# A change to a kernel

A Trainium2 kernel in Tile. Each change is traced through the code before it is run; then its result is given, and at the end why.

## The inputs

From the reference program:

~~~python
D_MODEL = 2048
BATCH = 1
SEQ = 256
DEPTH = 2
HEAD_DIM = 128
ROT_DIM = HEAD_DIM // 4
ROPE_THETA = 500000.0
NORM_EPS = 1e-6
D_FF = 4 * D_MODEL
D_PLE = 256
N_A_LAYERS = DEPTH // 2
N_B_LAYERS = DEPTH - N_A_LAYERS
QBLOCK = 128
NEG_INF = -1e30
FORCE_SCORE = 1e9
TINY = 1e-20
DILATED_GROUPS = ((128, 1), (512, 4), (2048, 16))
HEADS_PER_GROUP_A = D_MODEL // (2 * HEAD_DIM)
NSA_HEADS = D_MODEL // HEAD_DIM
NSA_KV_GROUPS = 4
CMP_LEN = 32
CMP_STRIDE = 16
CMP_HIDDEN = 2 * HEAD_DIM
SLC_LEN = 64
SLC_TOP_N = 16
WIN_LEN = 512
N_NSA_BRANCH = 3
kernel_name = "yoco_dilated_nsa_hybrid"
_drawn_inputs = setup_inputs
def setup_inputs(seed: int = 0) -> dict:
    key = jax.random.key(seed)
    ks = jax.random.split(key, 24)
    f32 = jnp.float32
    def nrm(k, shape, fan_in, scale=1.0):
        return jax.random.normal(k, shape, f32) * (scale * fan_in ** -0.5)
    def gain(k, shape):
        return 1.0 + 0.02 * jax.random.normal(k, shape, f32)
    GA = len(DILATED_GROUPS)
    a_in_cols = 3 * GA * HEADS_PER_GROUP_A * HEAD_DIM
    a_out_rows = HEADS_PER_GROUP_A * HEAD_DIM
    b_q_cols = NSA_HEADS * HEAD_DIM + N_NSA_BRANCH * NSA_HEADS
    kv_cols = 6 * NSA_KV_GROUPS * HEAD_DIM
    return {
        "x": jax.random.normal(ks[0], (BATCH, SEQ, D_MODEL), f32),
        "p": jax.random.normal(ks[1], (DEPTH, BATCH, SEQ, D_PLE), f32),
        "a_w_in": nrm(ks[2], (N_A_LAYERS, D_MODEL, a_in_cols), D_MODEL),
        "a_w_out": nrm(ks[3], (N_A_LAYERS, a_out_rows, D_MODEL), a_out_rows),
        "b_w_qg": nrm(ks[4], (N_B_LAYERS, D_MODEL, b_q_cols), D_MODEL),
        "b_w_out": nrm(ks[5], (N_B_LAYERS, NSA_HEADS * HEAD_DIM, D_MODEL), NSA_HEADS * HEAD_DIM),
        "kv_norm_g": gain(ks[6], (D_MODEL,)),
        "w_kv_shared": nrm(ks[7], (D_MODEL, kv_cols), D_MODEL),
        "cmp_pe_k": 0.1 * jax.random.normal(ks[8], (CMP_LEN, HEAD_DIM), f32),
        "cmp_w1_k": nrm(ks[9], (CMP_LEN * HEAD_DIM, CMP_HIDDEN), CMP_LEN * HEAD_DIM),
        "cmp_w2_k": nrm(ks[10], (CMP_HIDDEN, HEAD_DIM), CMP_HIDDEN, 2.0),
        "cmp_pe_v": 0.1 * jax.random.normal(ks[11], (CMP_LEN, HEAD_DIM), f32),
        "cmp_w1_v": nrm(ks[12], (CMP_LEN * HEAD_DIM, CMP_HIDDEN), CMP_LEN * HEAD_DIM),
        "cmp_w2_v": nrm(ks[13], (CMP_HIDDEN, HEAD_DIM), CMP_HIDDEN, 2.0),
        "attn_norm_g": gain(ks[14], (DEPTH, D_MODEL)),
        "mlp_norm_g": gain(ks[15], (DEPTH, D_MODEL)),
        "mlp_w1": nrm(ks[16], (DEPTH, D_MODEL, D_FF), D_MODEL),
        "mlp_w2": nrm(ks[17], (DEPTH, D_FF, D_MODEL), D_FF, 0.5),
        "ple_norm_g": gain(ks[18], (DEPTH, D_MODEL)),
        "ple_w_gate": nrm(ks[19], (DEPTH, D_MODEL, D_MODEL), D_MODEL),
        "ple_w_proj": nrm(ks[20], (DEPTH, D_PLE, D_MODEL), D_PLE, 0.5),
        "final_norm_g": gain(ks[21], (D_MODEL,)),
    }
def setup_inputs(seed=0):
    import zlib
    import numpy as np
    out = dict(_drawn_inputs(seed))
    spreads = {}
    factors = {'kv_norm_g': 6.148,
     'cmp_pe_k': 4.098,
     'attn_norm_g': 6.448,
     'mlp_norm_g': 3.634,
     'ple_norm_g': 64.0,
     'final_norm_g': 7.596,
     'cmp_pe_v': 8.0}
    for name, (base, spread) in spreads.items():
        noise = np.random.default_rng([zlib.crc32(name.encode()), seed]).standard_normal(out[name].shape)
        drawn = base * np.exp(spread * noise) if base else spread * noise
        out[name] = __import__('jax').numpy.asarray(drawn.astype(out[name].dtype))
    for name, factor in factors.items():
        out[name] = (out[name] * factor).astype(out[name].dtype)
    return out
~~~

## The kernel

This version passes the check below. Parts that the changes do not touch are left out, as marked.

~~~python
import math
from contextlib import ExitStack
import numpy as np
import concourse.bass as bass
import concourse.tile as tile
from concourse import mybir
from concourse._compat import with_exitstack
F32 = mybir.dt.float32
F32R = mybir.dt.float32r
AF = mybir.ActivationFunctionType
ALU = mybir.AluOpType
P = 128
D = 2048
T = 256
KT = D // P
DH = 128
EPS = 1e-6
SCALE = DH ** -0.5
NEG = -1e30
TINY = 1e-20
HA = 8
NGA = 3
HB = 16
GB = 4
NFB = 4
CH = 1024
ROPE_SWAP = [(j + 16) % 32 for j in range(32)]
WARM_UP = 9
UNIT_AHEAD = (0, 1, 2, 4, 5)
DMA_AHEAD = 7
SPLIT_AHEAD = 3
RAW_BUFS, HI_BUFS, LO_BUFS = 4, 6, 5
G_ATTN, G_MLP, G_PLE, G_KV, G_FIN = 0, 2, 4, 6, 7
def f32(ap):
    return ap.bitcast(F32)
def halved(ap):
    return ap.rearrange("p (h a s) -> p a h s", h=2, s=2)
def plain(ap):
    return ap.rearrange("p (a h s) -> p a h s", h=2, s=2)
class Program:
    def __init__(self):
        self.steps, self.active, self.waiting, self.after = [], [], [], []
    def op(self, fn):
        self.steps.append((None, fn))
    def chunk(self, src, fn):
        self.steps.append((src, fn))
    def collect(self, fn):
        kept, self.steps = self.steps, []
        fn()
        got, self.steps = self.steps, kept
        return got
    def advance(self):
        started, self.waiting = self.waiting, []
        going = []
        for g in self.active + started:
            try:
                (self.after if next(g) == "tensor" else going).append(g)
            except StopIteration:
                pass
        self.active = going
    def finish_tensor(self):
        after, self.after = self.after, []
        for g in after:
            self.begin(g)
    def until(self, cond):
        for _ in range(100):
            if cond():
                return
            self.advance()
            self.finish_tensor()
        raise RuntimeError("a step waits for what no earlier step makes")
    def begin(self, g):
        try:
            next(g)
            self.active.append(g)
        except StopIteration:
            pass
    def run(self, load, copy, sub):
        srcs = [s for s, _ in self.steps if s is not None]
        raw, hi, lo = {}, {}, {}
        loaded = at = copied = subbed = 0
        for src, fn in self.steps:
            if src is None:
                g = fn()
                if g is not None:
# ... lines 86 to 90 left out
            ahead = max(0, min(SPLIT_AHEAD, at - KT // 2 + 2))
            while loaded < len(srcs) and loaded <= at + DMA_AHEAD:
                if loaded >= RAW_BUFS and loaded - RAW_BUFS >= subbed:
                    break
                raw[loaded] = load(loaded, srcs[loaded])
                loaded += 1
            while copied < loaded and copied <= at + ahead + (ahead > 0):
                hi[copied] = copy(copied, raw[copied])
                copied += 1
            while subbed < copied and subbed <= at + ahead:
                lo[subbed] = sub(subbed, raw.pop(subbed), hi[subbed])
                subbed += 1
            if not starting:
                self.advance()
            self.waiting += fn(hi.pop(at), lo.pop(at)) or []
            self.finish_tensor()
            at += 1
        self.until(lambda: not self.active and not self.waiting)
@with_exitstack
def kernel_body(ctx: ExitStack, tc: tile.TileContext, a: dict, out: bass.AP):
    nc = tc.nc
    ctx.enter_context(tc.manual_schedule())
    prog = Program()
    const = ctx.enter_context(tc.tile_pool(name="const", bufs=1))
    xpool = ctx.enter_context(tc.tile_pool(name="x", bufs=1))
    stat = ctx.enter_context(tc.tile_pool(name="stat", bufs=2))
    tmp = ctx.enter_context(tc.tile_pool(name="tmp", bufs=2))
    xap = ctx.enter_context(tc.tile_pool(name="xa", bufs=KT))
    wpool = ctx.enter_context(tc.tile_pool(name="w", bufs=4))
    pspool = ctx.enter_context(tc.tile_pool(name="ps", bufs=1, space=bass.MemoryType.PSUM))
    cur = {}
    def open_pool(key):
        es = ExitStack()
        cur[key] = es.enter_context(tc.tile_pool(name=key, reuse_waits="tile", bufs=1))
        cur[key + "/es"] = es
    def close_pool(key):
        cur.pop(key)
        cur.pop(key + "/es").close()
    def bank():
        return pspool.tile([P, 512], F32, tag="mm", name="mm", bufs=4)
    def banks2():
        return pspool.tile([P, 2, 512], F32, tag="at", name="at", bufs=2)
    gains = const.tile([P, 8, KT], F32, name="gains")
    xg0 = xpool.tile([P, 2 * T + KT], F32, name="x0")
    nc.scalar.dma_start(xg0, a["xg0"])
    xp = [xg0[:, :2 * T]] + [xpool.tile([P, 2 * T], F32, name=f"x{j}") for j in range(1, KT // 2)]
    x = [xp[k // 2][:, k % 2 * T:(k % 2 + 1) * T] for k in range(KT)]
    ones = const.tile([P, P], F32, name="ones")
    nc.vector.memset(ones, 1.0)
    ident = const.tile([P, P], F32, name="ident")
    ropeC = const.tile([32, T], F32, name="ropeC")
    ropeS = const.tile([32, T], F32, name="ropeS")
    pair = const.tile([P, 64], F32, name="pair")
    warm = const.tile([P, 1], F32, name="warm")
    nc.scalar.copy(warm, ones[:, :1])
    def gain(gi, k):
        return xg0[:, 2 * T + k:2 * T + k + 1] if gi == G_ATTN else gains[:, gi, k:k + 1]
    def load_x(j, order="xTA"):
        nc.sync.dma_start(xp[j], a[order][:, j * 2 * T:(j + 1) * 2 * T])
    def load(n, src):
        t = wpool.tile([P, CH], F32, tag="raw", name="raw", bufs=RAW_BUFS)
        for c in pieces(n) if n == 0 else [slice(0, CH)]:
            nc.sync.dma_start(t[:, c], src[:, c])
        if n < KT // 2 - 1:
            load_x(n + 1)
        return t
    def pieces(n):
        return [slice(0, CH // 2), slice(CH // 2, CH)] if n < 2 else [slice(0, CH)]
    def copy(n, t):
        hi = wpool.tile([P, CH], F32R, tag="hi", name="whi", bufs=HI_BUFS)
        for i, c in enumerate(pieces(n)):
            nc.scalar.copy(hi[:, c], t[:, c])
            if n == i == 0:
                early.append(split_hi(1, G_ATTN))
        return hi
    def sub(n, t, hi):
        lo = wpool.tile([P, CH], F32R, tag="lo", name="wlo", bufs=LO_BUFS)
        for i, c in enumerate(pieces(n)):
            nc.vector.tensor_sub(lo[:, c], t[:, c], f32(hi)[:, c])
            if n == i == 0:
                split_lo(early[0], 1, G_ATTN)
                x_a0[1] = early[0]
        return lo
    early = []
    class Norm:
        def __init__(self):
            self.acc, self.n, self.done, self.r = None, 0, 0, None
        def square(self, k, eng=None):
            s = stat.tile([P, T], F32, tag="acc", name="acc") if self.n == 0 else \
                tmp.tile([P, T], F32, tag="sq", name="sq", bufs=3)
            if self.n == 0:
                self.acc = s
            if eng is None:
                nc.scalar.activation(s, x[k], AF.Square)
            else:
                eng.tensor_mul(s, x[k], x[k])
            self.n += 1
            return s
        def add(self, s, eng=None):
            if s is not self.acc:
                (eng or nc.vector).tensor_add(self.acc, self.acc, s)
            self.done += 1
        def column(self, parts, ps=None):
            if ps is None:
                ps = banks2()[:, 0, :] if parity[0] else bank()
            for j in range(2):
                for i, p in enumerate(parts):
                    nc.tensor.matmul(ps[:, j:j + 1], p[:, j * P:(j + 1) * P], ones[:, :1],
                                     start=i == 0, stop=i == len(parts) - 1)
            return ps
        def root(self, ps):
            self.v, self.z = (stat.tile([P, 2], F32, tag=n, name=n, bufs=1) for n in ("sv", "sz"))
            nc.vector.tensor_scalar(self.v, ps[:, :2], 1.0 / D, EPS, op0=ALU.mult, op1=ALU.add)
            nc.scalar.activation(self.z, self.v, AF.Sqrt)
        def invert(self, diag=True):
            v, z = self.v, self.z
            y, r = (stat.tile([P, 2], F32, tag=n, name=n, bufs=b) for n, b in (("sy", 1), ("col", 2)))
            nc.vector.reciprocal(y, z)
            nc.vector.tensor_mul(z, y, y)
            nc.vector.scalar_tensor_tensor(z, z, -0.5, v, op0=ALU.mult, op1=ALU.mult)
            nc.vector.scalar_tensor_tensor(r, z, 1.5, y, op0=ALU.add, op1=ALU.mult)
            self.col = r
            if diag:
                self.diag = stat.tile([P, T], F32, tag="diag", name="diag", bufs=1)
                for j in range(2):
                    nc.vector.tensor_scalar_mul(self.diag[:, j * P:(j + 1) * P], ident, r[:, j:j + 1])
        def spread(self, ps):
            nc.tensor.matmul(ps[:, 128:128 + T], ones, self.diag, start=True, stop=True)
            return ps[:, 128:128 + T]
        def factor(self, roped=False):
            while self.done < KT:
                yield
            yield "tensor"
            ps = self.column([self.acc])
            yield
            self.root(ps)
            yield
            self.invert()
            yield "tensor"
            rp = self.spread(ps)
            yield
            r = stat.tile([P, T], F32, tag="sr", name="sr", bufs=1)
            nc.scalar.copy(r, rp)
            if roped:
                yield
                self.rc = stat.tile([P, T], F32, tag="rc", name="rc", bufs=1)
                self.rs = stat.tile([32, T], F32, tag="rs", name="rs", bufs=1)
                nc.vector.tensor_mul(self.rs, r[:32, :], ropeS)
                nc.vector.tensor_copy(self.rc, r)
                nc.vector.tensor_mul(self.rc[:32, :], r[:32, :], ropeC)
            self.r = r
        @property
        def rb(self):
            return self.r
    def split_hi(k, gi, eng=None):
        t = xap.tile([P, 2 * T], F32R, tag="xa", name="xa")
        if eng is None:
            nc.scalar.activation(t[:, :T], x[k], AF.Identity, scale=gain(gi, k))
        else:
            eng.tensor_scalar_mul(t[:, :T], x[k], gain(gi, k))
        return t
    def split_lo(t, k, gi):
        nc.vector.scalar_tensor_tensor(t[:, T:], x[k], gain(gi, k), f32(t[:, :T]),
                                       op0=ALU.mult, op1=ALU.subtract)
    def split_x(k, gi, to, eng=None):
        t = split_hi(k, gi, eng)
        yield
        split_lo(t, k, gi)
        to[k] = t
    def renorm(k, gi, to, norm):
        t = split_hi(k, gi)
        s = norm.square(k)
        yield
        split_lo(t, k, gi)
        to[k] = t
        norm.add(s)
    def have(acts, k):
        prog.until(lambda: acts[k] is not None)
        return acts[k]
    def mm_tiles(hi, lo, tiles, run=1):
        for n in range(0, len(tiles), run):
            for ps, col, rhs, first, last in tiles[n:n + run]:
                nc.tensor.matmul(ps, hi[:, col:col + P], rhs, start=first, stop=False)
            for ps, col, rhs, first, last in tiles[n:n + run]:
                nc.tensor.matmul(ps[:, :T], lo[:, col:col + P], rhs[:, :T], start=False, stop=last)
    def sum_halves(ps):
        s = tmp.tile([P, T], F32, tag="es", name="es", bufs=4)
        nc.scalar.copy(s, ps[:, :T])
        t = tmp.tile([P, T], F32, tag="et", name="et", bufs=7)
        nc.vector.tensor_add(t, ps[:, T:], s)
        return t
    parity = [0]
    def four_banks():
        parity[0] ^= 1
        if parity[0]:
            return [bank() for _ in range(4)]
        return [p[:, i, :] for p in (banks2(), banks2()) for i in range(2)]
    def delayed(g, n):
        for _ in range(n):
            yield
        yield from g
    def quad(src, nk, acts, done, hooks=None, single_ring=False, late=False, twos=()):
        st = []
        for c in range(nk // 2):
            def step(hi, lo, c=c):
                if c == 0:
                    st.extend([bank() for _ in range(4)] if single_ring else four_banks())
                for i in range(2):
                    have(acts, 2 * c + i)
                mm_tiles(hi, lo, [(st[f], i * 512 + f * P, acts[2 * c + i], 2 * c + i == 0, 2 * c + i == nk - 1)
                                  for f in range(4) for i in range(2)], 2 if c in twos else 1)
                if c < nk // 2 - 1:
                    return []
                return [delayed(done(f, st[f]), f // 2 if late else 0) for f in range(4)]
            prog.chunk(src(c), step)
            for fn in (hooks or {}).get(c, ()):
                prog.op(fn)
    def single(src, acts, done, mid=(), ring=bank, twos=()):
        st = []
        for c in range(2):
            def step(hi, lo, c=c):
                if c == 0:
                    st.append(ring())
                tiles = []
                for i in range(8):
                    k = 8 * c + i
                    tiles.append((st[0], i * P, have(acts, k), k == 0, k == KT - 1))
                mm_tiles(hi, lo, tiles, 2 if c in twos else 1)
                return [done(st[0])] if c else []
            prog.chunk(src(c), step)
            if c == 0:
                for fn in mid:
                    prog.op(fn)
    def two_banks(mm):
        if mm:
            return [bank(), bank()]
        b = banks2()
        return [b[:, 0, :], b[:, 1, :]]
    def token_major(src, acts, done, hooks=None, ring=bank, whole=False, kt=KT, first=False):
        st = []
        for c in range(kt // 2):
# ... lines 332 to 355 left out
    def to_head(ps, norm, dst, roped, mark, late=0):
# ... lines 357 to 365 left out
        else:
            sh = tmp.tile([32, T], F32, tag="rsh", name="rsh", bufs=2)
# ... lines 368 to 371 left out
        mark()
    def split_to(dst, src):
        nc.scalar.copy(dst[:, :T], src)
        yield
        nc.vector.tensor_sub(dst[:, T:], src, f32(dst[:, :T]))
    def add_to_x(k, ps):
        nc.vector.tensor_add(x[k], ps[:, :T], x[k])
        nc.vector.tensor_add(x[k], ps[:, T:], x[k])
    def new_x():
        return [None] * KT
    def out_proj(src, nk, oT, gi, to, norm, hooks, single_ring, twos=()):
        for q in range(4):
            def done(f, ps, q=q):
                add_to_x(4 * q + f, ps)
                yield
                yield from renorm(4 * q + f, gi, to, norm)
            quad(lambda c, q=q: src[q * (nk // 2) + c], nk, oT, done, hooks if q == 0 else None,
                 single_ring and q == 0, True, twos if q == 0 else ())
            if q == 0 and single_ring:
                prog.op(lambda: parity.__setitem__(0, 1))
    def mlp(layer, xg, norm, to, norm2):
        def down(b, q, ps0, ps1, mm):
            c = slice(q * 512, (q + 1) * 512)
            if b == q == 0:
                cur["y"] = cur["h"].tile([P, 2, D], F32, name=f"y{layer}")
# ... lines 397 to 423 left out
        for b in range(NFB):
            h = [None] * 16
            for q in range(4):
                def done(f, ps, q=q, h=h):
                    t = sum_halves(ps)
                    yield
                    while norm.r is None:
                        yield
                    nc.vector.scalar_tensor_tensor(t, t, 0.0, norm.rb, op0=ALU.max, op1=ALU.mult)
                    yield
                    nc.scalar.activation(t, t, AF.Square)
                    ht = cur["h"].tile([P, 2 * T], F32R, tag="h", name="h", bufs=20)
                    yield from split_to(ht, t)
                    h[4 * q + f] = ht
# ... lines 438 to 445 left out
    def load_p(layer, to):
        for k in range(2):
            s = cur["h"].tile([P, T], F32, tag="ps", name="ps", bufs=2)
            nc.gpsimd.dma_start(s, a["pT"][layer][:, k * T:(k + 1) * T])
            t = cur["h"].tile([P, 2 * T], F32R, tag="pg", name="pg", bufs=2)
            yield
            yield from split_to(t, s)
            to[k] = t
    def ple(layer, pg, xg, norm, nxt, norm2, last):
        pj = [None] * KT
        gain_row = {}
        def load_gain():
            gain_row["row"] = f32(cur["h"].tile([P, 2 * T], F32R, tag="h", name="h", bufs=20))
            nc.sync.dma_start(gain_row["row"], a["g_last"])
        def last_quad(pt):
            kept, ps, xt = [], {}, {}
            keep = lambda: f32(cur["h"].tile([P, 2 * T], F32R, tag="h", name="h", bufs=20))
            halves = [slice(0, T), slice(T, 2 * T)]
            col = {}
            def row(j, k):
                hi, lo = kept[k // 2]
                xk, c = have(xg, k), slice(k % 2 * 512, k % 2 * 512 + 512)
                xh, xl = xk[:, j * P:(j + 1) * P], xk[:, T + j * P:T + (j + 1) * P]
                nc.tensor.matmul(ps[j], xh, hi[:, c], start=k == 0, stop=False)
                nc.tensor.matmul(ps[j], xl, hi[:, c], start=False, stop=False)
                nc.tensor.matmul(ps[j], xh, lo[:, c], start=False, stop=k == KT - 1)
            def turn(j, q, to):
                for f in range(4):
                    nc.tensor.transpose(to[:, f * P:(f + 1) * P], x[4 * q + f][:, j * P:(j + 1) * P], ident)
                return to
            def sums():
                prog.until(lambda: norm2.done == KT - 4)
                col["ps"] = banks2()
                norm2.column([norm2.acc], col["ps"][:, 1, :])
                for n in ("sv", "sz", "sy", "col"):
                    col[n] = stat.tile([P, 2], F32, tag=n, name=n, bufs=2 if n == "col" else 1)
                both = stat.tile([P, 4], F32, tag="sw", name="sw", bufs=1)
                col["sw"], col["ss"] = both[:, :2], both[:, 2:]
                nc.vector.tensor_scalar(col["sw"], col["ps"][:, 1, :2], 1.0 / D, EPS, op0=ALU.mult, op1=ALU.add)
            def gate(j):
                sg, xn = keep(), keep()
                s, w = col["ss"][:, j:j + 1], col["sw"][:, j:j + 1]
                for c in halves:
                    nc.scalar.activation(sg[:, c], ps[j][:, c], AF.Sigmoid, scale=norm.col[:, j:j + 1])
                nc.scalar.activation(warm, ones[:, :1], AF.Sqrt)
                for c in halves:
                    nc.vector.tensor_mul(xn[:, c], sg[:, c], pt[j][:, c])
                    nc.vector.tensor_add(xn[:, c], xn[:, c], xt[j][:, c])
                nc.scalar.activation(sg, xn, AF.Square, accum_out=s)
                nc.scalar.activation(col["sz"][:, j:j + 1], s, AF.Sqrt, scale=1.0 / D, bias=w)
                return xn
            def factor(j):
                s, w, v, z, y, r = (col[n][:, j:j + 1] for n in ("ss", "sw", "sv", "sz", "sy", "col"))
                nc.vector.scalar_tensor_tensor(v, s, 1.0 / D, w, op0=ALU.mult, op1=ALU.add)
                nc.vector.reciprocal(y, z)
                nc.vector.tensor_mul(z, y, y)
                nc.vector.scalar_tensor_tensor(z, z, -0.5, v, op0=ALU.mult, op1=ALU.mult)
                nc.vector.scalar_tensor_tensor(r, z, 1.5, y, op0=ALU.add, op1=ALU.mult)
                return r
            def by_feature(n, rb):
                q, i = divmod(n, 2)
                if i == 0:
                    outs[q] = keep()
                o, src = outs[q], xp[n].rearrange("p (f t) -> p f t", f=2)[:, :, :P]
                nc.vector.tensor_mul(o[:, halves[i]].rearrange("p (f t) -> p f t", f=2), src,
                                     rb[:, None, :].to_broadcast([P, 2, P]))
                if i:
                    nc.sync.dma_start(out[:, q * 512:(q + 1) * 512], o)
            def finish():
                xt[0] = turn(0, 3, xt[0])
                xn = gate(0)
                r = factor(0)
                diag = stat.tile([P, T], F32, tag="diag", name="diag", bufs=1)[:, :P]
# ... lines 519 to 525 left out
                nc.vector.scalar_tensor_tensor(o, xn, r, gain_row["row"], op0=ALU.mult, op1=ALU.mult)
                nc.sync.dma_start(out[:, 3 * 512:D], o)
                for n in range(5):
                    by_feature(n, rb)
# ... lines 530 to 536 left out
                for q, c0, c1, eng in ((0, 0, 256, nc.vector), (1, 0, 256, nc.scalar), (0, 256, 512, nc.vector),
# ... lines 538 to 551 left out
                    else:
                        nc.vector.tensor_scalar_mul(o[:, c0:c1], turned[q][:, c0:c1], r)
                    nc.sync.dma_start(dst, o[:, c0:c1])
            outs = {}
            for c in range(KT // 2):
# ... lines 557 to 571 left out
        def gate_done(k, ps):
# ... lines 573 to 583 left out
            yield
            if last or k < 12:
                s = norm2.square(k)
                if last:
# ... lines 588 to 590 left out
            else:
                yield from renorm(k, G_KV, nxt, norm2)
        for q in range(4):
            def proj_done(f, ps, q=q):
                s = tmp.tile([P, T], F32, tag="es", name="es", bufs=4)
                nc.scalar.copy(s, ps[:, :T])
                t = cur["h"].tile([P, T], F32, tag="pj", name="pj", bufs=8)
                nc.vector.tensor_add(t, ps[:, T:], s)
                pj[4 * q + f] = t
                return
                yield
            if q == 3 and last:
                pt = {}
                def pt_done(j, ps):
                    pt[j] = f32(cur["h"].tile([P, 2 * T], F32R, tag="h", name="h", bufs=20))
                    nc.scalar.copy(pt[j], ps)
                    return
                    yield
                parity[0] ^= 1
                token_major(lambda c: a["w_proj"][layer * 4 + q], pg, pt_done,
                            ring=bank if parity[0] else banks2, kt=2)
                last_quad(pt)
                return
            if q == 2 and last:
                prog.op(load_gain)
            quad(lambda c, q=q: a["w_proj"][layer * 4 + q], 2, pg, proj_done, twos=() if q else (0,))
            hooks = {4: [norm.factor]} if q == 0 else {}
            if q == 3 and not last:
                for c in range(6):
                    hooks[c] = [lambda k=k: split_x(k, G_KV, nxt) for k in (2 * c, 2 * c + 1)]
# ... lines 621 to 624 left out
    def start0():
        ps = bank()
        for _ in range(WARM_UP):
            nc.tensor.matmul(ps[:, :P], ones, ones, start=True, stop=True)
        open_pool("A")
        pa = cur["A"]
        cur["mA"] = pa.tile([P, 2, 2 * T], F32, name="mA")
    def tables():
        nc.sync.dma_start(gains, a["gains"])
        nc.sync.dma_start(ident, a["ident"])
        nc.sync.dma_start(ropeC, a["ropeCA"])
        nc.sync.dma_start(ropeS, a["ropeSA"])
        nc.sync.dma_start(cur["mA"].rearrange("p j t -> p (j t)"), a["mA"])
    prog.op(start0)
    def start_x(k):
        return split_x(k, G_ATTN, x_a0)
    prog.op(lambda: split_x(0, G_ATTN, x_a0, nc.vector))
    def square_pair(j):
        pa = cur["A"]
        if j == 0:
            cur["sum2"] = pa.tile([P, 2, 2 * T], F32, name="p", tag="p")[:, 0]
        total = cur["sum2"]
        s = f32(pa.tile([P, 2 * T], F32R, tag="oT", name="oT", bufs=HA)) if j else total
        nc.scalar.activation(s, xp[j], AF.Square)
        yield
        if j:
            nc.vector.tensor_add(total, total, s)
        if j == KT // 2 - 1:
            n_a0.acc = stat.tile([P, T], F32, tag="acc", name="acc")
            nc.vector.tensor_add(n_a0.acc, total[:, :T], total[:, T:])
            n_a0.done = KT
    qk, va, ready = {}, {}, {}
    oT = [None] * HA
    def qk_done(h, i, ps):
        if i == 0:
            qk[h] = cur["A"].tile([P, 6 * T], F32, tag="qk", name="qk", bufs=2)
            ready[h] = 0
        def mark():
            ready[h] += 1
        yield from to_head(ps, n_a0, qk[h][:, i * T:(i + 1) * T], True, mark)
    def v_done(u, j, ps):
        while n_a0.r is None:
            yield
        if j == 0:
            va[u] = cur["A"].tile([P, 2, 512], F32, tag="v12", name="v12", bufs=2) if u % 3 else \
                cur["A"].tile([P, 2, 2, 512], F32R, tag="v0", name="v0", bufs=2)
            ready["v", u] = 0
        v, col = va[u], n_a0.col[:, j:j + 1]
        nc.scalar.activation(v[:, j] if u % 3 else v[:, j, 0], ps, AF.Identity, scale=col)
        if not u % 3:
            yield
            nc.vector.scalar_tensor_tensor(v[:, j, 1], ps, col, f32(v[:, j, 0]), op0=ALU.mult, op1=ALU.subtract)
        ready["v", u] += 1
    sm = {}
    def a_scores(h):
        prog.until(lambda: ready.get(h) == 6)
        sb = banks2()
        for j in range(2):
            own = slice(j * P, (j + 1) * P)
            for g in (1, 2, 0):
                q, k = qk[h][:, g * T:(g + 1) * T], qk[h][:, (3 + g) * T:(4 + g) * T]
                nc.tensor.matmul(sb[:, j, T + (g - 1) * P:T + g * P] if g else sb[:, j, :T], q[:, own],
                                 k[:, own] if g else k, start=True, stop=True)
        yield
        pa = cur["A"]
        p = pa.tile([P, 2, 2 * T], F32, tag="p", name="p")
        s4 = pa.tile([P, 4], F32, tag="s4", name="s4", bufs=2)
        for j in range(2):
            nc.vector.tensor_tensor_reduce(out=p[:, j], in0=sb[:, j], in1=cur["mA"][:, j], scale=-SCALE, scalar=3e38,
                                           op0=ALU.add, op1=ALU.min, accum_out=s4[:, j:j + 1])
        yield
        for j in range(2):
            nc.scalar.activation(p[:, j], p[:, j], AF.Exp, bias=s4[:, j:j + 1], scale=-1.0,
                                 accum_out=s4[:, 2 + j:3 + j])
        yield
        nc.vector.reciprocal(s4[:, 2:4], s4[:, 2:4])
        for j in range(2):
            nc.vector.tensor_scalar_mul(p[:, j], p[:, j], s4[:, 2 + j:3 + j])
        sm[h] = p
    def a_transpose(h):
        prog.until(lambda: h in sm)
        p = sm.pop(h)
        tr = banks2()
        for i in range(4):
            for j in range(2):
                nc.tensor.transpose(tr[:, i // 2, (i % 2 * 2 + j) * P:(i % 2 * 2 + j + 1) * P],
                                    p[:, j, i * P:(i + 1) * P], ident)
        yield
        pt = cur["A"].tile([P, 2, 2, T], F32R, tag="pt", name="pt", bufs=2)
        pl = cur["A"].tile([P, 2 * T], F32, tag="pl", name="pl", bufs=2)
        early = tr[:, 0].rearrange("p (b t) -> p b t", b=2)
        nc.scalar.copy(pt[:, :, 0, :], early)
        nc.scalar.copy(pl, tr[:, 1])
        yield
        nc.vector.tensor_sub(pt[:, :, 1, :], early, f32(pt[:, :, 0, :]))
        sm[h, "T"] = pt, pl
    def a_pv(h, wide=False):
        u0, u1 = h // 4 * 3, h // 4 * 3 + 1 + h % 4 // 2
        prog.until(lambda: (h, "T") in sm and ready.get(("v", u0)) == ready.get(("v", u1)) == 2)
        pt, pl = sm.pop((h, "T"))
        pv = (banks2()[:, 0, :] if wide else bank())[:, :T]
        c = slice(h % 4 * P, (h % 4 + 1) * P)
        def far(j):
            for vp, pp in ((0, 0), (0, 1), (1, 0)):
                nc.tensor.matmul(pv, va[u0][:, j, vp, c], pt[:, j, pp, :], start=j == vp == pp == 0,
                                 stop=j == vp == 1)
        far(0)
        for g in range(2):
            n = slice((h % 2 * 2 + g) * P, (h % 2 * 2 + g + 1) * P)
            for j in range(2):
                nc.tensor.matmul(pv[:, j * P:(j + 1) * P], va[u1][:, j, n], pl[:, g * T + j * P:g * T + (j + 1) * P],
                                 start=False, stop=False)
        far(1)
        yield
        o = cur["A"].tile([P, 2 * T], F32R, tag="oT", name="oT", bufs=HA)
        nc.scalar.copy(plain(o[:, :T]), halved(pv))
        yield
        nc.vector.tensor_sub(plain(o[:, T:]), halved(pv), plain(f32(o[:, :T])))
        oT[h] = o
    def v_unit(u, hooks=None, ring=bank, first=False):
        token_major(lambda c: a["w_v"][u * 8 + c], x_a0, lambda j, ps: v_done(u, j, ps), hooks, ring, first=first)
    hooks = {c: [lambda k=k: start_x(k) for k in (2 * c + 2, 2 * c + 3)] for c in range(7)}
    hooks[4].append(tables)
    v_unit(0, hooks, banks2, True)
    prog.op(lambda: nc.vector.tensor_add(pair, ident[:, :64], ident[:, 64:]) and None)
    for h in range(HA):
        for i in range(6):
            single(lambda c, h=h, i=i: a["w_qk"][(h * 6 + i) * 2 + c], x_a0,
                   lambda ps, h=h, i=i: qk_done(h, i, ps), mid=
                   [lambda h=h: a_scores(h - 1)] if h and i == 1 else
                   [lambda h=h: a_transpose(h - 1)] if h and i == 3 else
                   [lambda i=i: square_pair(2 * i)] if not h and i < 4 else (),
                   twos=(0,) if i == 0 and h in UNIT_AHEAD or i == 5 and 0 < h < HA - 1 else
                   (1,) if h and i == 1 else ())
            if not h and i < 4:
                prog.op(lambda i=i: square_pair(2 * i + 1))
            if not h and i == 3:
                prog.op(lambda: n_a0.factor(True))
            if 0 < h < HA - 1 and i == 4:
                prog.op(lambda h=h: a_pv(h - 1))
            if h in (2, 3) and i < 4:
                prog.op(lambda j=4 * h - 8 + i: load_x(j, order="xT"))
        u = (1, 2, None, 3, 4, None, None, 5)[h]
        if h == HA - 1:
            v_unit(5, {2: [lambda: a_scores(HA - 1)], 6: [lambda: a_transpose(HA - 1)],
                       7: []})
        elif u:
            v_unit(u)
    out_proj(a["w_oA"], HA, oT, G_MLP, x_m0, n_m0,
             {0: [lambda: a_pv(HA - 2, True)], 1: [lambda: a_pv(HA - 1, True)]}, True, (0, 2))
    prog.op(lambda: close_pool("A"))
    prog.op(lambda: open_pool("h"))
    def plain_rope():
        nc.sync.dma_start(ropeC, a["ropeC"])
        nc.sync.dma_start(ropeS, a["ropeS"])
    prog.op(plain_rope)
    p0, p1 = [None] * 2, [None] * 2
# ... lines 782 to 785 left out
    def start1():
        while x_kv[KT - 1] is None or n_b1.r is None:
            yield
        close_pool("h")
        open_pool("O")
        kvt["o0"] = cur["O"].tile([P, 2 * T], F32R, tag="ob", name="ob", bufs=HB // 2)
# ... lines 792 to 796 left out
        kvt["vc"] = pb.tile([P, GB * DH], F32R, name="vc")
        nc.gpsimd.memset(f32(kvt["vc"]), 0.0)
        kvt["m0"] = pb.tile([P, P], F32, name="m0")
        kvt["m1"] = pb.tile([P, T], F32, name="m1")
        kvt["mc"] = pb.tile([P, 2, 2, 16], F32, name="mc")
# ... lines 802 to 804 left out
        kvt["gs"] = pb.tile([P, 2, 64], F32, name="gs")
        for j in range(2):
            kvt["pc", j] = pb.tile([P, P], F32R, name=f"pc{j}")
            kvt["pcT", j] = pb.tile([P, T], F32R, name=f"pcT{j}")
            for n in ("pc", "pcT"):
                nc.gpsimd.memset(f32(kvt[n, j]), 0.0)
        for n in ("w2_k", "w2_v"):
            zt[n] = pb.tile([P, 2, DH], F32, name=n)
            nc.gpsimd.dma_start(zt[n], a[n])
        for n in ("rcC", "rcS"):
            zt[n] = pb.tile([64, 32], F32, name=n)
# ... lines 816 to 818 left out
        for n in ("rk", "rv"):
            zt[n] = pc.tile([P, GB * T], F32, name=n)
        for j in range(2):
            zt["z", j] = pc.tile([P, 8, 2, GB, 16], F32R, name=f"z{j}")
            nc.gpsimd.memset(f32(zt["z", j]), 0.0)
        for n in ("pe_k", "pe_v"):
            zt[n] = pc.tile([P, 32], F32, name=n)
            nc.gpsimd.dma_start(zt[n], a[n])
    KW = 16 + 2 * T
    def k_tile():
        return cur["O"].tile([P, 2 * KW + 32], F32R, tag="ko", name="ko", bufs=GB)
    def o_tile(h):
        if h == 0:
            return kvt["o0"]
        if h < HB // 2:
            return cur["O"].tile([P, 2 * T], F32R, tag="ob", name="ob", bufs=HB // 2)
        if h >= HB - 4:
            return xap.tile([P, 2 * T], F32R, tag="xa", name="xa")
        g, at = ((0, 0), (0, 2 * T), (1, 2 * T - 64), (2, 2 * T - 128))[h - HB // 2]
        if h != HB // 2 + 1:
            pairs[g] = k_tile()
        return pairs[g][:, at:at + 2 * T]
    def kt(g, part):
        return kvt["k", g][:, part * KW:(part + 1) * KW]
    def kt_blocks(g, part, i):
        return kt(g, part)[:, 16:].rearrange("p (j n t) -> p j n t", j=2, n=2)[:, :, i, :]
    def raw_quad(n, i, hooks=None):
        def done(f, ps):
            def mark():
                ready[n] = ready.get(n, 0) + 1
            yield from to_head(ps, n_b1, lambda: zt[n][:, f * T:(f + 1) * T], False, mark, f)
        quad(lambda c: a["w_kv"][i * 8 + c], KT, x_kv, done, hooks)
    def key_quad(n, i, which, hooks=None, twos=()):
        def done(f, ps):
            t = tmp.tile([P, T], F32, tag="et", name="et", bufs=7)
            yield from to_head(ps, n_b1, t, True, lambda: None, 2 * f)
            t2 = t.rearrange("p (j t) -> p j t", j=2)
            yield
            nc.scalar.copy(kt_blocks(f, 0, which), t2)
            yield
            nc.vector.tensor_sub(kt_blocks(f, 1, which), t2, f32(kt_blocks(f, 0, which)))
            ready[n] = ready.get(n, 0) + 1
        quad(lambda c: a["w_kv"][i * 8 + c], KT, x_kv, done, hooks, twos=twos)
    def value_unit(n, i, hooks=None):
        def done(j, ps):
            col = n_b1.col[:, j:j + 1]
            if (n, 0) not in kvt:
                value_tiles(n, cur["S"])
            if j:
                nc.scalar.activation(kvt[n, 1], ps, AF.Identity, scale=col)
            else:
                v = kvt[n, 0]
                nc.scalar.activation(v[:, 0], ps, AF.Identity, scale=col)
                yield
                nc.vector.scalar_tensor_tensor(v[:, 1], ps, col, f32(v[:, 0]), op0=ALU.mult, op1=ALU.subtract)
            ready[n, j] = True
        token_major(lambda c: a["w_kv"][i * 8 + c], x_kv, done, hooks, banks2)
    def z_group(n, b):
        prog.until(lambda: ready.get("r" + n) == GB)
        raw, pe, z = zt["r" + n], zt["pe_" + n], zt["z", b % 2]
        zf = cur["C"].tile([P, GB, 15, 8], F32, tag="zf", name="zf", bufs=2)
        part = list(raw.ap[0])
        win = bass.AP(tensor=raw.tensor, offset=raw.offset + 8 * b, ap=[part, [T, GB], [16, 15], [1, 8]])
        for g in range(GB):
            nc.vector.tensor_add(zf[:, g], win[:, g],
# ... lines 884 to 886 left out
        for g in range(GB):
            nc.scalar.copy(h4[:, g], zf[:, g])
        yield
        for g in range(GB):
            nc.vector.tensor_sub(l4[:, g], zf[:, g], f32(h4[:, g]))
        ready["z", n, b] = True
    def compress(n, ring, then):
        st = []
        for c in range(8):
            def step(hi, lo, c=c):
                b = c // 2
                prog.until(lambda: ("z", n, b) in ready)
                z = zt["z", b % 2]
                if c == 0:
                    st.append(ring()[:, :256])
                for i in range(4):
                    zl = z[:, 4 * (c % 2) + i].rearrange("p a g n -> p (a g n)")
                    cols = slice(i * 256, (i + 1) * 256)
                    nc.tensor.matmul(st[0], zl, hi[:, cols], start=c == 0 and i == 0, stop=False)
                    nc.tensor.matmul(st[0], zl, lo[:, cols], start=False, stop=c == 7 and i == 3)
                return [gelu(n, st[0])] if c == 7 else []
            prog.chunk(a["w_c1"][(0 if n == "k" else 8) + c], step)
# ... lines 909 to 912 left out
    def gelu(n, ps):
        s = tmp.tile([P, T], F32, tag="et", name="et", bufs=7)
        nc.scalar.copy(s, ps)
        yield
        if n == "k":
# ... lines 918 to 922 left out
        t = tmp.tile([64, T], F32, tag="et", name="et", bufs=7)
        u = tmp.tile([64, T], F32, tag="et", name="et", bufs=7)
# ... lines 925 to 936 left out
        ps = bank()
# ... lines 938 to 940 left out
        if n == "k":
            uT = cur["B"].tile([P, P], F32, name="uT", tag="uT", bufs=1)
            nc.scalar.copy(uT, ps[:, :P])
        else:
            uT = cur["B"].tile([P, 8, 3, 16], F32, name="uT3")
            nc.scalar.copy(uT, ps[:, :P].rearrange("p (b n) -> p b n", n=16)[:, :, None, :]
                           .to_broadcast([P, 8, 3, 16]))
        yield
        yield "tensor"
        yield from (comp_k(uT) if n == "k" else comp_v(uT))
    def comp_k(uT):
        ps = bank()
# ... lines 953 to 956 left out
        kc = cur["B"].tile([64, DH], F32, name="kc")
        nc.scalar.mul(kc, ps[:64, :DH], 0.5)
        yield
        w = cur["B"].tile([64, 32], F32, name="kcr")
# ... lines 961 to 967 left out
        ps = bank()
# ... lines 969 to 976 left out
    def comp_v(uT):
        ps = bank()
        for g in range(GB):
            for k in range(2):
                nc.tensor.matmul(ps[:48, g * DH:(g + 1) * DH], uT[:, 4 * k + g].rearrange("p a n -> p (a n)"),
                                 zt["w2_v"][:, k, :], start=k == 0, stop=k == 1)
        yield
        v = kvt["vc"]
        nc.scalar.mul(v[:48], ps[:48, :], 0.5)
        yield
        nc.vector.scalar_tensor_tensor(v[32:48], ps[32:48, :], 0.5, f32(v[32:48]), op0=ALU.mult, op1=ALU.subtract)
        ready["vc"] = True
    def zipped(one, two):
        for i in range(max(len(one), len(two))):
            prog.steps += one[i] if i < len(one) else []
            prog.steps += two[i] if i < len(two) else []
    def by_chunk(steps):
        out = []
        for s in steps:
            if s[0] is not None:
                out.append([])
            out[-1].append(s)
        return out
    def both(f, g):
        zipped(by_chunk(prog.collect(f)), by_chunk(prog.collect(g)))
# ... lines 1002 to 1009 left out
    def value_tiles(n, pool):
        kvt[n, 0] = pool.tile([P, 2, GB * DH], F32R, name=n + "0")
        kvt[n, 1] = pool.tile([P, GB * DH], F32, name=n + "1")
    def start_heads():
        close_pool("C")
        open_pool("S")
    prog.op(start_heads)
    def pt_tile():
        return cur["S"].tile([P, 6 * T], F32R, tag="pt", name="pt", bufs=1)
    def q_tile():
        return cur["S"].tile([P, 2 * T], F32R, tag="qT", name="qT", bufs=1)
# ... lines 1021 to 1055 left out
    def q_done(h, ps):
        t = sum_halves(ps)
        sh = tmp.tile([32, T], F32, tag="rsh", name="rsh", bufs=2)
        nc.vector.stream_shuffle(sh, t[:32, :], ROPE_SWAP)
        nc.vector.tensor_mul(t, t, n_b1.rc)
        nc.vector.tensor_mul(sh, sh, n_b1.rs)
        nc.vector.tensor_add(t[:32, :], t[:32, :], sh)
        yield
        d = q_tile()
        nc.scalar.copy(d[:, :T], t)
        nc.vector.tensor_sub(d[:, T:], t, f32(d[:, :T]))
        qT[h] = d
    def b_scores(h, ring=bank):
# ... lines 1069 to 1083 left out
        ps = cur["S"]
        p = ps.tile([P, 3 * T], F32, tag="p", name="p", bufs=2)
        nm = ps.tile([P, 6], F32, tag="nm", name="nm", bufs=3)
        sums = ps.tile([P, 3, 2], F32, tag="sums", name="sums", bufs=3)
        ce = ps.tile([P, 32], F32, tag="ce", name="ce", bufs=3)
# ... lines 1089 to 1097 left out
        for i, dst, src, mask in parts:
# ... lines 1099 to 1102 left out
        for i, dst, src, mask in parts:
# ... lines 1104 to 1122 left out
    def b_transpose(h):
# ... lines 1124 to 1127 left out
        for i, src in enumerate((p[:, :P], p[:, T:T + P], p[:, P:T], p[:, 2 * T:2 * T + P],
                                 p[:, T + P:2 * T], p[:, 2 * T + P:], f32(pc))):
            nc.tensor.transpose(tr[:, i * P:(i + 1) * P], src, ident)
        yield
        pt = pt_tile()[:, :4 * T].rearrange("p (b a t) -> p b a t", b=2, a=2)
        pl = cur["S"].tile([P, T], F32, tag="pl", name="pl", bufs=1)
# ... lines 1134 to 1146 left out
        pt, pl = sm.pop(("bT", h))
        pv = (banks2()[:, 0, :] if wide else bank())[:, :T]
# ... lines 1149 to 1173 left out
        prog.op(lambda key=key: close_pool(key))
# ... lines 1175 to 1180 left out
def _quads(w):
    k, n = w.shape
    return w.reshape(k // 256, 2, P, n // 512, 512).transpose(3, 0, 2, 1, 4).reshape(-1, P, CH)
def _singles(w):
    n = w.shape[1] // P
    return w.reshape(2, 8, P, n, P).transpose(3, 0, 2, 1, 4).reshape(-1, P, CH)
def _feature_major(v):
    k = v.shape[1]
    return v.T.reshape(k // P, P, -1).transpose(1, 0, 2).reshape(P, -1)
def _order():
    return np.arange(T).reshape(T // 4, 2, 2).transpose(1, 0, 2).ravel()
def _tables():
# ... lines 1193 to 1195 left out
    def cs(pos):
        ang = pos.astype(f)[:, None] * inv[None, :]
        c, s = np.cos(ang).astype(f), np.sin(ang).astype(f)
        return np.concatenate([c, c], 1), np.concatenate([-s, s], 1)
# ... lines 1200 to 1204 left out
    c, s = cs(np.tile(cmp_pos, GB))
# ... lines 1206 to 1251 left out
def kernel(**inputs):
# ... lines 1253 to 1259 left out
    args = {n: nc.dram_tensor(f"in_{n}", v.shape, _mybir.dt.from_np(v.dtype), kind="ExternalInput").ap()
            for n, v in laid.items()}
    out = nc.dram_tensor("out_0", (P, T // P * D), F32, kind="ExternalOutput").ap()
# ... lines 1263 to 1269 left out
~~~

## The check

Each version is built for the chip and then run in the instruction-level simulator with its race detector on. The run must end, and the outputs must be finite and agree with the reference within bounds. A version can fail by a data race, a semaphore race, a deadlock, NaN or inf, wrong values, a read of memory that it has not written, or a refusal by the build. The simulator fills memory that was never written with NaN and refuses most reads of bytes that still belong to an earlier tile. Tile gives a tile its slot at its first write; tiles of one tag take their slots in the order in which the code first writes them, while other ready work may be reordered; a deadlock over slots is found when the kernel is built.

## Change 1, to the kernel above

~~~diff
--- before.py
+++ after.py
@@ -117,6 +117,7 @@
     tmp = ctx.enter_context(tc.tile_pool(name="tmp", bufs=2))
     xap = ctx.enter_context(tc.tile_pool(name="xa", bufs=KT))
     wpool = ctx.enter_context(tc.tile_pool(name="w", bufs=4))
+    dpool = ctx.enter_context(tc.tile_pool(name="bounce", bufs=1, space=bass.MemoryType.DRAM))
     pspool = ctx.enter_context(tc.tile_pool(name="ps", bufs=1, space=bass.MemoryType.PSUM))
     cur = {}
     def open_pool(key):
@@ -128,6 +129,14 @@
         cur.pop(key + "/es").close()
     def bank():
         return pspool.tile([P, 512], F32, tag="mm", name="mm", bufs=4)
+    def bounce(src, name, to):
+        m = src.shape[1] // 4
+        d = dpool.tile([P, 4 * m], F32, tag=name, name=name, bufs=2)
+        nc.sync.dma_start(d, src)
+        yield
+        d4 = d.rearrange("(a s) (b n) -> b s a n", a=4, b=4)
+        for b in range(4):
+            nc.sync.dma_start(to[32 * b:32 * b + 32], d4[b])
     def banks2():
         return pspool.tile([P, 2, 512], F32, tag="at", name="at", bufs=2)
     gains = const.tile([P, 8, KT], F32, name="gains")
@@ -700,7 +709,28 @@
         nc.vector.reciprocal(s4[:, 2:4], s4[:, 2:4])
         for j in range(2):
             nc.vector.tensor_scalar_mul(p[:, j], p[:, j], s4[:, 2 + j:3 + j])
-        sm[h] = p
+        if h == HA - 1:
+            sm[h] = p
+            return
+        yield from a_turn(h, p)
+    def a_turn(h, p):
+        pa = cur["A"]
+        z = pa.tile([P, 4 * T], F32, tag="z", name="zA", bufs=1)
+        nc.vector.transpose(z.rearrange("p (b i j r) -> p j i b r", b=4, i=4, j=2), p.rearrange("p j (i b s) -> p j i b s", i=4, b=4))
+        yield
+        w = pa.tile([P, 4, T], F32, tag="w", name="wA", bufs=1)
+        yield from bounce(z, "dA", w)
+        yield
+        yield
+        pt = pa.tile([P, 2, 2, T], F32R, tag="pt", name="pt", bufs=1)
+        w5 = w.rearrange("p a (i j r) -> p i j a r", i=4, j=2)
+        pt6 = pt.rearrange("p i l (j a r) -> p l i j a r", j=2, a=4)
+        for i in range(2):
+            nc.scalar.copy(pt6[:, 0, i], w5[:, i])
+        yield
+        for i in range(2):
+            nc.vector.tensor_sub(pt6[:, 1, i], w5[:, i], f32(pt6[:, 0, i]))
+        sm[h, "T"] = pt, [[w5[:, 2 + g, j] for j in range(2)] for g in range(2)]
     def a_transpose(h):
         prog.until(lambda: h in sm)
         p = sm.pop(h)
@@ -710,14 +740,15 @@
                 nc.tensor.transpose(tr[:, i // 2, (i % 2 * 2 + j) * P:(i % 2 * 2 + j + 1) * P],
                                     p[:, j, i * P:(i + 1) * P], ident)
         yield
-        pt = cur["A"].tile([P, 2, 2, T], F32R, tag="pt", name="pt", bufs=2)
-        pl = cur["A"].tile([P, 2 * T], F32, tag="pl", name="pl", bufs=2)
+        pt = cur["A"].tile([P, 6 * T], F32R, tag="qk", name="pt", bufs=2)[:, :4 * T]
+        pt = pt.rearrange("p (i l t) -> p i l t", i=2, l=2)
+        pl = cur["A"].tile([P, 4 * T], F32, tag="z", name="zA", bufs=1)[:, :2 * T]
         early = tr[:, 0].rearrange("p (b t) -> p b t", b=2)
         nc.scalar.copy(pt[:, :, 0, :], early)
         nc.scalar.copy(pl, tr[:, 1])
         yield
         nc.vector.tensor_sub(pt[:, :, 1, :], early, f32(pt[:, :, 0, :]))
-        sm[h, "T"] = pt, pl
+        sm[h, "T"] = pt, [[pl[:, g * T + j * P:g * T + (j + 1) * P] for j in range(2)] for g in range(2)]
     def a_pv(h, wide=False):
         u0, u1 = h // 4 * 3, h // 4 * 3 + 1 + h % 4 // 2
         prog.until(lambda: (h, "T") in sm and ready.get(("v", u0)) == ready.get(("v", u1)) == 2)
@@ -732,7 +763,7 @@
         for g in range(2):
             n = slice((h % 2 * 2 + g) * P, (h % 2 * 2 + g + 1) * P)
             for j in range(2):
-                nc.tensor.matmul(pv[:, j * P:(j + 1) * P], va[u1][:, j, n], pl[:, g * T + j * P:g * T + (j + 1) * P],
+                nc.tensor.matmul(pv[:, j * P:(j + 1) * P], va[u1][:, j, n], pl[g][j],
                                  start=False, stop=False)
         far(1)
         yield
@@ -752,16 +783,13 @@
             single(lambda c, h=h, i=i: a["w_qk"][(h * 6 + i) * 2 + c], x_a0,
                    lambda ps, h=h, i=i: qk_done(h, i, ps), mid=
                    [lambda h=h: a_scores(h - 1)] if h and i == 1 else
-                   [lambda h=h: a_transpose(h - 1)] if h and i == 3 else
+                   [lambda h=h: a_pv(h - 1)] if 0 < h < HA - 1 and i == 5 else
                    [lambda i=i: square_pair(2 * i)] if not h and i < 4 else (),
-                   twos=(0,) if i == 0 and h in UNIT_AHEAD or i == 5 and 0 < h < HA - 1 else
-                   (1,) if h and i == 1 else ())
+                   twos=(0,) if i == 0 and h in UNIT_AHEAD else (1,) if h and i == 1 or 0 < h < HA - 1 and i == 5 else ())
             if not h and i < 4:
                 prog.op(lambda i=i: square_pair(2 * i + 1))
             if not h and i == 3:
                 prog.op(lambda: n_a0.factor(True))
-            if 0 < h < HA - 1 and i == 4:
-                prog.op(lambda h=h: a_pv(h - 1))
             if h in (2, 3) and i < 4:
                 prog.op(lambda j=4 * h - 8 + i: load_x(j, order="xT"))
         u = (1, 2, None, 3, 4, None, None, 5)[h]
~~~

### Trace

1. The diff, in order.
 - `dpool`: a DRAM pool, `bufs=1`.
 - `bounce`: DRAM tile `[P, 4*m]`, one DMA out, one yield, four DMAs back into 32-partition slices, all on `nc.sync`.
 - `a_scores`: h = 7 keeps `sm[h] = p`; other heads continue in `a_turn`.
 - `a_turn`: tags `z`, `w`, `pt` (one slot each) in pool A, DRAM tag `dA` (`bufs=2`), a Vector transpose, Scalar copies, Vector subtracts.
 - `a_transpose`: `pt` moves to tag `qk`, `pl` to tag `z`; `sm` now holds a nested list.
 - `a_pv`: the moving operand becomes `pl[g][j]`.
 - Head loop: `a_transpose(h-1)` at i = 3 goes; `a_pv(h-1)` moves from after i = 4 to the middle of i = 5; `twos` changes.

2. Transpose shapes. `z` has 4T = 1024 columns, and b·i·j = 4·4·2 leaves r = 32. `p` is `[P,2,512]`, and i·b = 16 leaves s = 32. Both operands iterate j, i, b, then 32. The output strides are 32, 64, 256, 1 with counts 2, 4, 4, 32, which is four free dimensions. The Trainium skill describes an operand's layout as four step/count pairs with the partitions counted separately, so this fits. Input and output are in SBUF, where Vector transposes 32×32 blocks. `p` is fp32, as is `z`.

3. Does the block transpose plus the bounce give a full transpose? For partition block a, z[32a+s, b, i, j, r] = p[32a+r, j, 128i+32b+s]. In `bounce`, m = 1024/4 = 256, and `d4` is b, s, a, n with s = 32, n = 256. `d4[b]` is `[32,4,256]` and `to[32b:32b+32]` of `w [P,4,256]` is `[32,4,256]`. Hence w[32b+s, a, (i,j,r)] = p[32a+r, j, 128i+32b+s]. Trip b=0 fills partitions 0-31, b=2 fills 64-95, b=3 fills 96-127. With a=3, s=5, b=2, r=7, i=1, j=0: w[69, 3, 64+0+7] holds p[103, 0, 197], and 197 = 128+69. Key 69 of block 1, query 103: correct.

4. Consumer layout. `w5[key,i,j,a,r]` is copied to `pt6[:,0,i]`, that is, to pt[key, i, 0, 128j+32a+r]. The old form put transpose (i,j), i < 2, at `pt[:, i, 0, j*P:]`. The two are equal. The low part goes to l = 1 through `pt6[:,1,i]`; each subtract operand has at most three free dimensions. Every element of `pt` is written: i = 0,1, l = 0,1, all 256 columns. The remaining blocks are `w5[:, 2+g, j]`, `[P,4,32]` with strides 256 and 1, in query order 32a+r, as the old `pl[:, g*T+j*P:]` was.

5. Is `pl[g][j]` legal for TensorE? It is fp32 in SBUF on 128 partitions, with 128 moving elements against `pv[:, j*P:(j+1)*P]` of 128. The dimensionality differs from the output's (4×32 against 128), but the element counts and iteration order agree, and steps within a partition are ordinary operand steps. No printed line demands equal rank. `va[u1]` is fp32 too. A build assertion on rank remains a residual doubt.

6. Ordering through DRAM. The skill's DMA page warns that two DMAs on one queue are not ordered and a read needs the first's completion semaphore. Here `d` is a pool tile, so the write and the four reads are in its access history and Tile emits the wait. The same history orders `z` (transpose, then DMA), and `w` (four DMAs, then the Scalar copies, the Vector subtracts and the matmuls). Closed by `d = dpool.tile(...)` being the object both sides address.

7. Can the sync queue stall for ever? The DMA of `z` waits for Vector, which waits for the scores matmuls; weights loaded later queue behind it. The scores matmuls stand earlier in code and use `qk[h]`, complete by `ready.get(h) == 6`. No wait points to later code, provided slots release in code order, taken next.

8. Slots.
 - `w`: w(0) is written after `a_scores(0)` in head 1, last read by `a_pv(0)` in the middle of i = 5 of head 1. w(1) is written in head 2 after i = 1. A middle trip, w(3): read in head 4, w(4) written in head 5. The last, w(6): read by `a_pv(6)` in `out_proj`; head 7 uses no `w`.
 - `pt`: the same spans, and head 7 takes tag `qk` instead, so pt(6) living beside pt(7) needs no second slot.
 - `z`: z(6) is read by its DMA during head 7; `pl` of head 7 writes at hook 6 of `v_unit(5)`, over ten chunks later.
 - `qk`: the ninth tile takes qk[6]'s slot, whose last reader is `a_scores(6)`; qk[7] keeps the other slot.
 - `p`: p(6) is last read by the transpose early in head 7, p(7) is written after hook 2 of `v_unit(5)`. `sum2` ends in head 0.

9. Do the generators reach `sm[h,"T"]` in time? `a_turn` adds yields: from scores about eight in all. Between the scores op and the pv op there are eight chunks. If a yield is short, `prog.until` in `a_pv` advances the rest, up to 100 rounds, so no missed producer. Lines of `run` on ops are left out, but either way `until` covers it. For h = 7, `sm[7] = p` meets `a_transpose`'s wait.

10. The PV bank in the middle of i = 5. The `mm` ring has four banks: i2, i3, i4, i5, then pv takes i2's slot. i2's results were finished about five chunks earlier; `to_head` is partly left out, but its generator advances every chunk. i5's accumulation stays open in its own bank, and pv's first matmul clears only its own bank. The pv bank is then reused four tiles on, after two yields of evacuation.

11. Value tiles with the later pv. `a_pv(3)` in head 4 reads units 0 and 2; unit 4 is written only after head 4's last chunk and takes unit 1's slot, last read by `a_pv(1)`. Unit 5 takes unit 2's slot after head 7. The half-unit shift crosses no v unit.

12. Last head's branch: `[P,6T]` sliced to 4T = 1024, i=2, l=2, t=256; `pl` is the first 512 columns of a 1024-column tile, all written by the copy from `tr[:,1]`. Its list of slices equals the old indexing.

13. Space in pool A: `pt` loses 4 KiB, `pl` loses 2×2 KiB; `z` and `w` add 4 KiB each. Net zero.

14. Weighing: the layout algebra closes, every new tile is filled before its read, and slot orders hold in code order. The riskiest new access is the DRAM read-back into `w`, closed by `d` being a tracked pool tile. Remaining doubt rests on builder acceptance of the four-dimension transpose and of the `[P,4,32]` moving operand. The forecast is a pass.

Verdict before the run: it passes the check (chance of passing: 80 in 100).

### Result

The version passed the check. It also gave the right result on a Trainium2 chip.

## Why change 1 passed

A near version deadlocked:

~~~text
DeadlockException: Deadlock detected!
Tile pt_4062 (needed by I-4064, InstTensorCopy from kernel.py::746) is waiting for a slot of tag 'pt' (without tag= or offset=, a tile's tag is its name) of pool 'A' (bufs=1); all of that tag's slots are held by pt_3814.
Tile raw_4154 (needed by I-4155, InstDMACopy from kernel.py::162) is waiting for a slot of tag 'raw' (without tag= or offset=, a tile's tag is its name) of pool 'w' (bufs=4); all of that tag's slots are held by raw_4029, raw_4056, raw_4078, raw_4119.
[cut]
~~~

From that version to this one:

~~~diff
--- before.py
+++ after.py
@@ -741,6 +741,7 @@
                                     p[:, j, i * P:(i + 1) * P], ident)
         yield
-        pt = cur["A"].tile([P, 2, 2, T], F32R, tag="pt", name="pt", bufs=1)
-        pl = cur["A"].tile([P, 4, T], F32, tag="w", name="wA", bufs=1).rearrange("p a t -> p (a t)")[:, :2 * T]
+        pt = cur["A"].tile([P, 6 * T], F32R, tag="qk", name="pt", bufs=2)[:, :4 * T]
+        pt = pt.rearrange("p (i l t) -> p i l t", i=2, l=2)
+        pl = cur["A"].tile([P, 4 * T], F32, tag="z", name="zA", bufs=1)[:, :2 * T]
         early = tr[:, 0].rearrange("p (b t) -> p b t", b=2)
         nc.scalar.copy(pt[:, :, 0, :], early)
~~~

The place most easily broken is the last head. `a_turn` gives `pt` one slot, and pt(6) stays live until `a_pv(HA - 2, True)` in `out_proj`. `a_transpose(7)` writes its own `pt` before that, from hook 6 of `v_unit(5)`.

The kept lines put it elsewhere. `tag="qk"` is a ring of two whose older tile, qk[6], is last read by `a_scores(6)` early in head 7. `tag="z"` takes the slot of z(6), which the first DMA of `bounce` has read. Neither wait points to later code.

The near version asked for `tag="pt", bufs=1` and for `tag="w"`. The message shows the first: pt_4062 waits while pt_3814 holds the only slot. pt_3814 is likely pt(6), which `a_pv(6)` must read. The blocked `nc.scalar.copy` likely stands ahead of the Scalar copies of later weights, so four `raw` tiles stay held and raw_4154 waits too. `a_pv(6)` also reads value unit 5, whose Scalar activations in `v_done` are issued after the last chunk of `v_unit(5)` and so likely stand behind the same blocked copy; that closes the ring. The weights of the chunks before `a_pv(6)` are copied ahead by `run`, so the waiting `raw` tile is more likely a consequence than the link that closes it. The `w` slot, held by w(6) until the same reader, would likely block as well; the printed message does not name it.

The message shows that a tile waits while every slot of its tag is held; that a slot is released only after all accesses of its holder is how Tile generates releases. Before the change, `bufs=2` on `pt` and `pl` protected this overlap.

The trace in hindsight. The forecast was right. Step 8 decided it, with "head 7 takes tag `qk` instead, so pt(6) living beside pt(7) needs no second slot"; the near version's deadlock is that very overlap.

Recounted: eight yields, eight chunks between scores and PV, bank order i2 to i5, index 197, zero net bytes. 

The build's acceptance settles the doubts of steps 5 and 14 about the four-dimension transpose and the `[P,4,32]` moving operand. The chip run gave the right result with the DRAM read-back of step 6.

Steps 9 and 10 leaned on left-out lines of `run` and `to_head`; step 6 took Tile's tracking of the DRAM tile as given.

To carry over. When a tag is cut to one slot, look for the iteration that takes another path or whose reader is postponed, here the last head, and check that the slot's old tile has its last reader in code before the new tile's first write.
